# A change to a kernel

A Trainium2 kernel in Tile for eight cores. Each change is traced through the code before it is run; then its result is given, and at the end why.

## The inputs

From the reference program:

~~~python
D_MODEL = 1024
BATCH = 1
SEQ = 1024
DEPTH = 2
N_MIXERS = 2
N_ATTN_LAYERS = (DEPTH + 1) // 2
N_MLSTM_LAYERS = DEPTH // 2
ATTN_HEADS = 16
ATTN_HEAD_DIM = D_MODEL // ATTN_HEADS
DILATION_PATTERNS = ((128, 1), (512, 4), (2048, 16))
N_GROUPS = len(DILATION_PATTERNS)
ATTN_GROUP_WIDTH = ATTN_HEADS * ATTN_HEAD_DIM
ATTN_IN_WIDTH = 3 * N_GROUPS * ATTN_GROUP_WIDTH
REL_BUCKETS = 32
REL_MAX_DISTANCE = 2048
MLSTM_HEADS = 4
MLSTM_V_DIM = D_MODEL // MLSTM_HEADS
MLSTM_QK_DIM = MLSTM_V_DIM // 2
MLSTM_CHUNK = 64
CONV_WIDTH = 4
MLSTM_QK_WIDTH = 2 * MLSTM_HEADS * MLSTM_QK_DIM
MLSTM_VW = MLSTM_HEADS * MLSTM_V_DIM
MLSTM_IN_WIDTH = MLSTM_QK_WIDTH + MLSTM_VW + D_MODEL + 2 * MLSTM_HEADS
D_FF = 4 * D_MODEL
EPS = 1e-6
kernel_name = "hybrid_dilated_attn_mlstm_trunk"
_drawn_inputs = setup_float32
def setup_float32(seed: int = 0) -> dict:
    key = jax.random.key(0)
    ks = jax.random.split(key, 20)
    f32 = jnp.float32
    res_scale = (2.0 * DEPTH) ** -0.5
    nrm = lambda k, shape, sc: jax.random.normal(k, shape, f32) * sc
    f_bias = jnp.linspace(3.0, 6.0, MLSTM_HEADS, dtype=f32)
    gate_bias = jnp.concatenate([
        nrm(ks[9], (N_MLSTM_LAYERS, MLSTM_HEADS), 0.1),
        f_bias[None] + nrm(ks[10], (N_MLSTM_LAYERS, MLSTM_HEADS), 0.1)], axis=-1)
    return {
        "x": nrm(ks[0], (BATCH, SEQ, D_MODEL), 1.0),
        "mixer_norm": 1.0 + nrm(ks[1], (DEPTH, D_MODEL), 0.02),
        "mlp_norm": 1.0 + nrm(ks[2], (DEPTH, D_MODEL), 0.02),
        "rel_bias": nrm(ks[3], (REL_BUCKETS, N_GROUPS, ATTN_HEADS), 0.5),
        "attn_w_in": nrm(ks[4], (N_ATTN_LAYERS, D_MODEL, ATTN_IN_WIDTH), D_MODEL ** -0.5),
        "attn_q_gain": 1.0 + nrm(ks[5], (N_ATTN_LAYERS, N_GROUPS, ATTN_HEAD_DIM), 0.02),
        "attn_k_gain": 1.0 + nrm(ks[6], (N_ATTN_LAYERS, N_GROUPS, ATTN_HEAD_DIM), 0.02),
        "attn_w_out": nrm(ks[7], (N_ATTN_LAYERS, ATTN_GROUP_WIDTH, D_MODEL), ATTN_GROUP_WIDTH ** -0.5 * res_scale),
        "mlstm_w_in": nrm(ks[8], (N_MLSTM_LAYERS, D_MODEL, MLSTM_IN_WIDTH), D_MODEL ** -0.5),
        "mlstm_gate_bias": gate_bias,
        "mlstm_conv_w": nrm(ks[11], (N_MLSTM_LAYERS, CONV_WIDTH, MLSTM_QK_WIDTH), CONV_WIDTH ** -0.5),
        "mlstm_conv_b": nrm(ks[12], (N_MLSTM_LAYERS, MLSTM_QK_WIDTH), 0.02),
        "mlstm_out_gain": 1.0 + nrm(ks[13], (N_MLSTM_LAYERS, MLSTM_HEADS, MLSTM_V_DIM), 0.02),
        "mlstm_w_out": nrm(ks[14], (N_MLSTM_LAYERS, MLSTM_VW, D_MODEL), MLSTM_VW ** -0.5 * res_scale),
        "mlp_w_in": nrm(ks[15], (DEPTH, D_MODEL, D_FF), D_MODEL ** -0.5),
        "mlp_w_out": nrm(ks[16], (DEPTH, D_FF, D_MODEL), D_FF ** -0.5 * res_scale),
    }
def setup_float32(seed=0):
    import zlib
    import numpy as np
    out = dict(_drawn_inputs(seed))
    spreads = {}
    factors = {'mixer_norm': 7.587,
     'mlp_norm': 3.364,
     'attn_q_gain': 8.0,
     'attn_k_gain': 8.0,
     'mlstm_conv_b': 200.0,
     'mlstm_out_gain': 186.36}
    for name, (base, spread) in spreads.items():
        noise = np.random.default_rng([zlib.crc32(name.encode()), seed]).standard_normal(out[name].shape)
        drawn = base * np.exp(spread * noise) if base else spread * noise
        out[name] = __import__('jax').numpy.asarray(drawn.astype(out[name].dtype))
    for name, factor in factors.items():
        out[name] = (out[name] * factor).astype(out[name].dtype)
    return out
def setup_inputs():
    return {k: jnp.asarray(v).astype(jnp.bfloat16) for k, v in setup_float32(0).items()}
~~~

## The kernel

This version passes the check below. Parts that the changes do not touch are left out, as marked.

~~~python
import math
import numpy as np
import ml_dtypes
import concourse.bass as bass
from concourse import mybir
F16 = mybir.dt.float16
BF16 = mybir.dt.bfloat16
F32 = mybir.dt.float32
ACT = mybir.ActivationFunctionType
ALU = mybir.AluOpType
X = mybir.AxisListType.X
GROUPS = [list(range(8))]
# ... lines 13 to 19 stand in the diff
def _bucket(dist):
    d = np.maximum(dist.astype(np.float32), np.float32(1.0))
    large = 16 + (np.log(d / np.float32(16)) / np.float32(math.log(2048 / 16)) * np.float32(16)).astype(np.int32)
    large = np.minimum(large, 31)
    return np.where(dist < 16, dist, large)
def _consts(nc):
# ... lines 26 to 34 left out
    c["oneb"] = np.ones((128, 128)).astype(b16)
    c["blk16"] = blk.astype(f16)
    c["negm"] = np.where(np.triu(np.ones((128, 128))) > 0, 0.0, NEG).astype(f32)
    e2 = np.zeros((128, 8, 128))
    for b in range(8):
        e2[8 + b, b, :64] = -1
        e2[b, b, 64:] = -1
    c["e2"] = e2.reshape(128, 1024).astype(b16)
    oh = np.zeros((33, 6, 384))
    for g, (_, dil) in enumerate(PATTERNS):
        for u in range(384):
# ... lines 46 to 51 left out
            oh[:, g, u] = col
            oh[:, 3 + g, 383 - u] = col
    c["oh"] = oh.reshape(33, 6 * 384).astype(b16)
# ... lines 55 to 60 left out
    return {k: nc.inline_tensor(v, name="const_" + k) for k, v in c.items()}
class K:
    def __init__(self, tc, ins, outs):
        self.tc, self.nc, self.ins, self.out = tc, tc.nc, ins, outs[0]
# ... lines 65 to 71 stand in the diff
        else:
            self.nc.sync.dma_start(out=t[:].rearrange("p (a b) -> p a b", a=src.shape[1]), in_=src)
        return t
    def plan_ring(self):
        i = self.ins
        kp = lambda m: m.rearrange("(k p) n -> p k n", p=128)
        wo0 = i["attn_w_out"][0].rearrange("(R h i j) n -> h R i (j n)", R=8, h=2, i=16)
        wm, wo1 = i["mlstm_w_in"][0], i["mlstm_w_out"][0]
        w1 = lambda l: [kp(i["mlp_w_in"][l, :, c * 512:(c + 1) * 512]) for c in range(8)]
        w2r = [kp(i["mlp_w_out"][0, c * 512:(c + 1) * 512, :]) for c in range(8)]
# ... lines 82 to 93 stand in the diff
    def rstd(self, ss, n, pool, extra=None):
        nc = self.nc
        ln = pool.tile([128, 1], F32, name="nln", tag="nln", bufs=4)
        rs = pool.tile([128, 1], F32, name="nrs", tag="nrs", bufs=4)
        nc.scalar.activation(out=ln[:], in_=ss, func=ACT.Ln, scale=1.0 / n, bias=self.eps[:, 0:1])
        nc.scalar.activation(out=rs[:], in_=ln[:], func=ACT.Exp, scale=-0.5)
        if extra is not None:
            r2 = pool.tile([128, 1], F32, name="nrs2", tag="nrs2", bufs=4)
            nc.vector.tensor_scalar(out=r2[:], in0=rs[:], scalar1=extra, scalar2=None, op0=ALU.mult)
# ... lines 103 to 106 left out
    def accs(self, W, name):
        return [self.ps((128, n, W), F32, name) for _, n in self.groups(W)]
    def residual(self, g, acc, scale, xres, xnew):
        m0, n = g
        self.nc.vector.scalar_tensor_tensor(out=xnew[:, m0:m0 + n, :], in0=acc[:], scalar=scale, in1=xres[:, m0:m0 + n, :], op0=ALU.mult, op1=ALU.add)
    def norm(self, x, W, gcol, lnb, hT, mask=None):
        nc, p = self.nc, self.mp
        ssp = self.ps((128, W), F32, "ssp")
        gs = self.groups(W)
        for i, (m0, n) in enumerate(gs):
            sq = p.tile([128, 4, W], BF16, name="nsq", tag="nsq", bufs=3)
            nc.scalar.activation(out=sq[:, 0:n, :], in_=x[:, m0:m0 + n, :], func=ACT.Square)
            for m in range(n):
                nc.tensor.matmul(ssp[:], self.oneb[:], sq[:, m, :], start=(m0 + m == 0), stop=(m0 + m == 7))
        ln = p.tile([128, W], F32, name="nln", tag="nln2", bufs=1)
        nc.scalar.activation(out=ln[:], in_=ssp[:], func=ACT.Ln, scale=1.0 / 1024, bias=self.eps[:, 0:1])
        rs = p.tile([128, W], F32, name="nrs", tag="nrs2", bufs=1)
        nc.scalar.activation(out=rs[:], in_=ln[:], func=ACT.Exp, scale=-0.5, bias=lnb)
        if mask is not None:
            nc.vector.tensor_tensor(out=rs[:, 0:3], in0=rs[:, 0:3], in1=mask, op=ALU.mult)
        for k in range(8):
            nc.vector.scalar_tensor_tensor(out=hT[:, k, :], in0=x[:, k, :], scalar=self.vecT[:, gcol + k:gcol + k + 1], in1=rs[:], op0=ALU.mult, op1=ALU.mult)
    def mlp_up(self, hT, W):
        nc, p = self.nc, self.mp
        hid = p.tile([128, 32, W], F16, name="hid", tag="hid", bufs=1)
        for c in range(8):
            w = self.take(8)
            ac = [self.ps((128, 2, W), F32, "m1") for _ in range(2)]
# ... lines 135 to 143 left out
            for e in range(2):
                r = p.tile([128, 2, W], F16, name="mrelu", tag="mrelu", bufs=4)
                nc.scalar.activation(out=r[:], in_=ac[e][:], func=ACT.Relu)
                nc.vector.tensor_tensor(out=hid[:, c * 4 + e * 2:c * 4 + e * 2 + 2, :], in0=r[:], in1=r[:], op=ALU.mult)
        return hid
    def mlp0(self, hT, W, xres, xnew):
# ... lines 150 to 153 left out
        for c in range(8):
            w = self.take(4)
            order = [(f, m) for m in range(8) for f in range(4)] if c == 7 else [(f, m) for f in range(4) for m in range(8)]
            for f, m in order:
                gi = [i for i, (a, n) in enumerate(gs) if a <= m < a + n][0]
                nc.tensor.matmul(ac[gi][:, m - gs[gi][0], :], w[:, f, m * 128:(m + 1) * 128], hid[:, c * 4 + f, :], start=gi not in started, stop=(c == 7 and f == 3), skip_group_check=True)
                started.add(gi)
                if c == 7 and f == 3 and m == gs[gi][0] + gs[gi][1] - 1:
                    self.residual(gs[gi], ac[gi], 64.0, xres, xnew)
    def mlp1(self, hT, xres):
# ... lines 164 to 170 stand in the diff
                w = self.take(8)
                order = [(k, m) for m in range(4) for k in range(8)] if c == 3 else [(k, m) for k in range(8) for m in range(4)]
                for i, (k, m) in enumerate(order):
                    nc.tensor.matmul(ac[:, m, :], w[:, k, m * 128:(m + 1) * 128], hid[:, c * 8 + k, :], start=(c == 0 and i == 0), stop=(c == 3 and k == 7), skip_group_check=True)
            x4 = p.tile([128, 4, 128], BF16, name="x4", tag="x4", bufs=2)
            nc.vector.scalar_tensor_tensor(out=x4[:], in0=ac[:], scalar=64.0, in1=xres[:, n * 4:n * 4 + 4, :], op0=ALU.mult, op1=ALU.add)
            t = self.ps((128, 4, 128), BF16, "ftp")
# ... lines 178 to 182 left out
            with tc.collective(replica_groups=GROUPS, shared_outs=[fsb[:, n, :]], sems=1) as cc:
                (recv,) = cc.sems
                inc = cc.remote_dma_broadcast_einops(fsb[:, n, :], fo[n].rearrange("(q t) c -> q (t c)", q=16), remote_sem=recv, repeat="R q n -> S (R q) n")
                cc.wait_inc(recv, inc, acquire=[fsb[:, n, :]])
            nc.sync.dma_start(out=self.out[0, :, n * 512:(n + 1) * 512].rearrange("(p t) c -> p t c", t=8), in_=fsb[:, n, :].rearrange("p (t c) -> p t c", t=8))
    def attention(self):
        tc, nc, ins, ap = self.tc, self.nc, self.ins, self.ap
        pid = self.pid
        C = self.C
        x = ins["x"]
        qk = {}
        va = [ap.tile([128, 24, 128], F16, name=f"va{h}") for h in range(2)]
        ball = ap.tile([128, 12, 256], BF16, name="ball")
        for g in range(3):
            for w in range(2):
                for h in range(2):
                    qk[g, w, h] = ap.tile([128, 1024], F16, name=f"qk{g}{w}{h}")
        e2 = ap.tile([128, 8, 128], BF16, name="e2")
        oh = ap.tile([33, 6, 384], BF16, name="oh")
        rb = ap.tile([33, 6], BF16, name="rb")
        bp = tc.sbuf_pool(name="bp", bufs=1, reuse_waits="tile")
        bpool = bp.__enter__()
        wq = bpool.tile([128, 9, 8, 128], BF16, name="wq")
# ... lines 206 to 211 stand in the diff
            nc.sync.dma_start(out=xst[i][:], in_=x[0, i * 128:(i + 1) * 128, :])
        def loadw(b):
            nc.sync.dma_start(out=wq[:, b, :, :], in_=wsrc[:, b, :, bass.ds(pid, 1), :].rearrange("p k c n -> p k (c n)"))
        for i in range(4):
            loadx(i)
        for b in (0, 3):
            loadw(b)
        for i in range(4, 8):
# ... lines 220 to 244 stand in the diff
        def evict(k, half, t):
            o, g = xT[:, k, half * 512:(half + 1) * 512], self.vecT[:, k:k + 1]
            if k % 2 == 0:
                nc.scalar.activation(out=o, in_=t[:], func=ACT.Copy, scale=g)
            else:
                nc.vector.tensor_scalar(out=o, in0=t[:], scalar1=g, scalar2=None, op0=ALU.mult)
        def xtrans(t, k, i):
            nc.tensor.matmul(t[:, (i % 4) * 128:(i % 4 + 1) * 128], xst[i][:, k * 128:(k + 1) * 128], D[i][:], start=True, stop=True)
# ... lines 253 to 255 left out
        tiles = [self.ps(name="xtp") for _ in range(8)]
# ... lines 257 to 263 left out
        for g in range(3):
            for w in range(2):
                for h in range(2):
                    t = qk[g, w, h]
# ... lines 268 to 271 left out
        nc.gpsimd.memset(va[0][:, :, 64:128], 1.0)
        nc.gpsimd.memset(va[1][:, :, 0:64], 1.0)
        def perm(apx, g):
            return apx if g == 0 else apx.rearrange("p (i r) -> p r i", r=DIL[g])
        def dst(t, rows, g, half):
            if g == 0:
                return t[rows, half * 512:(half + 1) * 512]
            return t[rows, :].rearrange("p (r h i) -> p r h i", r=DIL[g], h=2)[:, :, half, :]
        sqp = tc.sbuf_pool(name="sqp", bufs=1, reuse_waits="tile")
        e1p = sqp.__enter__()
        pend = []
        def finish():
            if not pend:
                return
            g, w, half, acc, sq = pend.pop()
            sp = self.ps(name="ssps")
            nc.tensor.matmul(sp[:], self.blk16[:], sq[:], start=True, stop=True)
            rs = e1p.tile([128, 512], F32, name="qrs", tag="qrs", bufs=2)
            nc.scalar.activation(out=rs[:], in_=sp[:], func=ACT.Ln, scale=256.0 / 64, bias=self.eps[:, 0:1])
            nc.scalar.activation(out=rs[:], in_=rs[:], func=ACT.Exp, scale=-0.5)
            for h in range(2):
                r = slice(h * 64, h * 64 + 64)
                nc.vector.scalar_tensor_tensor(
                    out=dst(qk[g, w, h], r, g, half), in0=perm(acc[r, :], g), scalar=self.qkg[r, w * 3 + g:w * 3 + g + 1],
                    in1=perm(rs[r, :], g), op0=ALU.mult, op1=ALU.mult)
        def unit(g, w, half):
            acc = self.ps(name="qkps")
# ... lines 299 to 311 left out
        def vunit(g, b4):
            acc = self.ps((128, 4, 128), F32, "vps")
# ... lines 314 to 317 left out
            nc.vector.tensor_copy(out=va[0][:, o:o + 4, 0:64], in_=acc[:, :, 0:64])
            nc.scalar.copy(out=va[1][:, o:o + 4, 64:128], in_=acc[:, :, 64:128])
        m2s = {}
        def spass(g):
            m2 = ap.tile([128, 2, 8, 2], F32, name="m2", tag="m2", bufs=3)
            nc.gpsimd.memset(m2[:], NEG)
            m2s[g] = m2
            for h in range(2):
                q, kk = qk[g, 0, h], qk[g, 1, h]
                bS = ball[:, (g * 2 + h) * 2 + 1, :]
                if g < 2:
                    for u in range(4):
                        sp = self.ps((128, 4, 128), F32, "sps")
                        first = (u == 0) if g == 0 else True
                        for e in range(2):
                            b = u * 2 + e
                            qs = q[:, b * 128:(b + 1) * 128]
                            if first and e == 0:
                                o = sp[:, 1, :]
                                nc.tensor.matmul(o, self.idb[:], bS[:, 128:256], start=True, stop=False)
                                nc.tensor.matmul(o, qs, kk[:, b * 128:(b + 1) * 128], start=False, stop=True)
                            else:
                                o = sp[:, 2 * e:2 * e + 2, :].rearrange("p a b -> p (a b)")
                                nc.tensor.matmul(o, self.idb[:], bS, start=True, stop=False)
                                nc.tensor.matmul(o, qs, kk[:, (b - 1) * 128:(b + 1) * 128], start=False, stop=True)
                        s0 = 1 if first else 0
                        nc.vector.tensor_reduce(out=m2[:, h, u * 2:u * 2 + 2, :].rearrange("p a b -> p (a b)")[:, s0:4], in_=sp[:, s0:4, :], axis=X, op=ALU.max)
                else:
                    for u in range(2):
                        sp = self.ps((128, 4, 128), F32, "sps")
                        for e in range(4):
                            b = u * 4 + e
                            nc.tensor.matmul(sp[:, e, :], self.idb[:], bS[:, 128:256], start=True, stop=False)
                            nc.tensor.matmul(sp[:, e, :], q[:, b * 128:(b + 1) * 128], kk[:, b * 128:(b + 1) * 128], start=False, stop=True)
                        nc.vector.tensor_reduce(out=m2[:, h, u * 4:u * 4 + 4, 0], in_=sp[:], axis=X, op=ALU.max)
        mT = {}
        def mtrans(g):
            mx = ap.tile([128, 128], BF16, name="mx", tag="mx", bufs=3)
            nc.gpsimd.memset(mx[:], 0.0)
            m2 = m2s[g]
            nc.vector.tensor_tensor(out=mx[:, 0:16].rearrange("p (h b) -> p h b", h=2), in0=m2[:, :, :, 0], in1=m2[:, :, :, 1], op=ALU.max)
            tp = self.ps((128, 128), BF16, "mtp")
# ... lines 360 to 386 stand in the diff
        unit(1, 0, 0)
# ... lines 388 to 394 stand in the diff
        unit(0, 1, 1)
        unit(1, 0, 1)
        unit(1, 1, 1)
        spass(0)
        unit(2, 0, 1)
        unit(2, 1, 1)
# ... lines 401 to 443 stand in the diff
            pv = [self.ps(name="pv") for _ in range(2)]
            started = [False, False]
            def mm(bank, o, lhsT, rhs):
# ... lines 447 to 456 left out
            def pvs():
                g, un, pos, pt = queue.pop(0)
                for (kb, qb, nq), o0 in zip(un, pos):
                    vv = va[h][:, g * 8 + kb, :]
# ... lines 461 to 468 left out
                    else:
                        for half in range(2):
                            mm(half, pv[half][:].rearrange("p (i r) -> p r i", r=8)[:, qb, :], vv, pt[:, o0 + half * 64:o0 + half * 64 + 64])
            for g, un in units:
                q, kk = qk[g, 0, h], qk[g, 1, h]
                sp = self.ps(name="stps")
                off, pos = 0, []
                for (kb, qb, nq) in un:
                    n = nq * 128
                    o = sp[:, off:off + n]
                    nc.tensor.matmul(o, self.idb[:], ball[:, (g * 2 + h) * 2, 0:n], start=True, stop=False)
                    nc.tensor.matmul(o, kk[:, kb * 128:(kb + 1) * 128], q[:, qb * 128:qb * 128 + n], start=False, stop=True)
                    pos.append(off)
                    off += n
                pt = cpool.tile([128, 512], F16, name="pt", tag="pt", bufs=4)
                nc.scalar.activation(out=pt[:, 0:off], in_=sp[:, 0:off], func=ACT.Exp)
# ... lines 485 to 491 left out
            for half in range(2):
                rec = cpool.tile([128, 512], F32, name="rec", tag="rec", bufs=2)
                nc.scalar.activation(out=rec[nr, :], in_=pv[half][dr, :], func=ACT.Ln)
                nc.scalar.activation(out=rec[nr, :], in_=rec[nr, :], func=ACT.Exp, scale=-1.0)
                nc.vector.tensor_tensor(out=yw[nr, half * 4:half * 4 + 4, 3:131], in0=pv[half][nr, :].rearrange("p (a b) -> p a b", a=4),
                                        in1=rec[nr, :].rearrange("p (a b) -> p a b", a=4), op=ALU.mult)
# ... lines 498 to 500 left out
            ya = self.yall[h]
            with tc.collective(replica_groups=GROUPS, shared_outs=[ya[:]], sems=1) as cc:
                (recv,) = cc.sems
# ... lines 504 to 510 stand in the diff
        nc.vector.tensor_copy(out=self.x0T[:, :, 0:3], in_=th[:, :, 0:3])
        t = self.ps((128, 8, 128), BF16, "x0p")
# ... lines 513 to 518 stand in the diff
        for half in range(2):
            bc = []
            for g in range(3):
                t = self.ps(name="mbc")
                for bb in range(4):
                    if g == 0:
                        nc.tensor.matmul(t[:, bb * 128:(bb + 1) * 128], e2[:, half * 4 + bb, :], mT[g][:], start=True, stop=True)
                    elif g == 1:
                        nc.tensor.matmul(t[:, bb * 128:(bb + 1) * 128], e2[:, bb * 2 + half, :], mT[g][:], start=True, stop=True)
                    else:
                        for bx in (2 * bb, 2 * bb + 1):
                            nc.tensor.matmul(t[:, bx * 64:(bx + 1) * 64], e2[:, bx, :], mT[g][:, half * 64:(half + 1) * 64], start=True, stop=True)
                bc.append(t)
            res.append(bc)
        return res
    def make_vec(self):
        nc = self.nc
        t = self.ps((128, 128), BF16, "vecp")
        nc.tensor.transpose(t[:], self.vec[:], self.idb[:])
        nc.vector.tensor_copy(out=self.vecT[:], in_=t[:, 0:86])
        nc.vector.tensor_scalar(out=self.qkg[:, 0:3], in0=self.vecT[:, 80:83], scalar1=0.125, scalar2=None, op0=ALU.mult)
        nc.vector.tensor_copy(out=self.qkg[:, 3:6], in_=self.vecT[:, 83:86])
    def mlstm(self, x2, x3):
        tc, nc, ins, mp, pp = self.tc, self.nc, self.ins, self.mp, self.pp
        C = self.C
        hT = mp.tile([128, 8, 131], F16, name="hT", tag="hT", bufs=1)
        self.norm(x2, 131, 8, self.lnb[:, 0:1], hT, mask=self.cm[:, 16:19])
        qkp = mp.tile([128, 8, 131], F16, name="qkp")
        qks = mp.tile([128, 8, 128], F16, name="qks")
        def qkproj(t0):
            w = self.take(8)
            for t2 in range(2):
                acc = self.ps((128, 2, 131), F32, "qkps2")
# ... lines 552 to 555 left out
                (nc.scalar.copy if t2 else nc.vector.tensor_copy)(out=qkp[:, t0 + t2 * 2:t0 + t2 * 2 + 2, :], in_=acc[:])
        def conv(t0):
            cps = self.ps((128, 4, 128), F32, "cps")
# ... lines 559 to 563 left out
        gp = self.ps((128, 8), F32, "gps")
        for k in range(8):
            nc.tensor.matmul(gp[:], hT[:, k, 3:131], self.wg[:, k, :], start=(k == 0), stop=(k == 7))
        gt = mp.tile([128, 8], F32, name="gt")
        nc.vector.tensor_tensor(out=gt[:], in0=gp[:], in1=self.gb[:], op=ALU.add)
# ... lines 569 to 578 left out
        bps = self.ps((128, 8), F32, "bps2")
# ... lines 580 to 586 left out
        abp = self.ps((128, 4, 128), F32, "abp")
        for h in range(4):
            nc.vector.tensor_scalar(out=dg[:, h, :], in0=self.id32[:], scalar1=a[:, h:h + 1], scalar2=None, op0=ALU.mult)
            nc.tensor.matmul(abp[:, h, :], self.ones32[:], dg[:, h, :], start=True, stop=True)
        abc = mp.tile([128, 4, 128], F32, name="gabc")
        nc.scalar.copy(out=abc[:], in_=abp[:])
# ... lines 593 to 599 left out
        for h in range(4):
            nc.vector.scalar_tensor_tensor(out=ng[:, h, :], in0=gl[:, h, :], scalar=-1.0, in1=self.negm[:], op0=ALU.mult, op1=ALU.add)
            nc.scalar.activation(out=E[:, h, :], in_=ng[:, h, :], func=ACT.Exp, bias=a[:, h:h + 1])
            nc.vector.tensor_tensor_reduce(out=jk[:], in0=gl[:, h, :], in1=self.id32[:], scale=1.0, scalar=0.0, op0=ALU.mult, op1=ALU.add, accum_out=glt[:, h:h + 1])
# ... lines 604 to 615 left out
        vaug = mp.tile([128, 4, 257], F16, name="vaug")
        nc.gpsimd.memset(vaug[:, :, 256:257], 1.0)
        for n in range(2):
            acc = self.ps((128, 2, 256), F32, "vps2")
# ... lines 620 to 624 left out
        stx = mp.tile([128, 1028], F16, name="stx")
        kt = self.ps((128, 4, 128), F16, "ktp")
        kw = mp.tile([128, 4, 128], F16, name="kw")
        for h in range(4):
            nc.tensor.transpose(kt[:, h, :], qks[:, 4 + h, :], self.id16[:])
        for h in range(4):
            nc.vector.tensor_scalar(out=kw[:, h, :], in0=kt[:, h, :], scalar1=wse[:, h:h + 1], scalar2=None, op0=ALU.mult)
        for h in range(4):
            sps = self.ps((128, 257), F32, "stp")
            nc.tensor.matmul(sps[:], kw[:, h, :], vaug[:, h, :], start=True, stop=True)
            nc.scalar.activation(out=stx[:, h * 257:(h + 1) * 257], in_=sps[:], func=ACT.Copy, scale=1.0 / 16)
        sall = self.sall
        with tc.collective(replica_groups=GROUPS, shared_outs=[sall[:]], sems=1) as cc:
# ... lines 638 to 643 stand in the diff
        for n in range(2):
            acc = self.ps(name="ops")
            w = self.take(8)
            for k in range(8):
                nc.tensor.matmul(acc[:], hT[:, k, 3:131], w[:, k, :], start=(k == 0), stop=(k == 7))
            nc.scalar.activation(out=go[:, n * 512:(n + 1) * 512], in_=acc[:], func=ACT.Tanh, scale=0.5)
        sc = 128 ** -0.5
        st = self.ps((128, 4, 128), F32, "sint")
        W = mp.tile([128, 4, 128], F16, name="Wi")
        for h in range(4):
            nc.tensor.matmul(st[:, h, :], qks[:, 4 + h, :], qks[:, h, :], start=True, stop=True)
        nc.vector.scalar_tensor_tensor(out=W[:], in0=st[:], scalar=sc, in1=E[:], op0=ALU.mult, op1=ALU.mult)
        nl = mp.tile([128, 4, 257], F32, name="nl")
        for h in range(4):
# ... lines 658 to 663 stand in the diff
        nc.vector.tensor_copy(out=ABall[:], in_=abb[:])
        cm = self.cm
        boff = mp.tile([128, 9, 4], F32, name="boff")
        nc.vector.memset(boff[:, 0, :], 0.0)
        for r in range(7):
            nc.vector.tensor_tensor(out=boff[:, r + 1, :], in0=boff[:, r, :], in1=ABall[:, r, 4:8], op=ALU.add)
# ... lines 670 to 672 left out
        nc.vector.tensor_tensor(out=gam[:], in0=ga[:], in1=cm[:, 8:16].unsqueeze(2).to_broadcast([128, 8, 4]), op=ALU.add)
# ... lines 674 to 678 left out
        nc.vector.tensor_tensor(out=wd[:], in0=gam[:], in1=P[:].unsqueeze(1).to_broadcast([128, 8, 4]), op=ALU.subtract)
        wr = mp.tile([128, 8, 4], F32, name="gwr")
        nc.scalar.activation(out=wr[:], in_=wd[:], func=ACT.Exp)
        mb = mp.tile([128, 8, 4], F32, name="gmb")
        nc.vector.tensor_tensor(out=mb[:], in0=ABall[:, :, 4:8], in1=cm[:, 0:8].unsqueeze(2).to_broadcast([128, 8, 4]), op=ALU.mult)
        bo = mp.tile([128, 4], F32, name="gbo")
        nc.vector.tensor_reduce(out=bo[:], in_=mb[:].rearrange("p r h -> p h r"), axis=X, op=ALU.add)
        Pp = mp.tile([128, 4], F32, name="gPp")
        nc.vector.tensor_tensor(out=Pp[:], in0=P[:], in1=bo[:], op=ALU.add)
# ... lines 688 to 692 left out
        nc.vector.scalar_tensor_tensor(out=dd[:, 2, :], in0=b[:, 0:4], scalar=-1.0, in1=G[:], op0=ALU.mult, op1=ALU.subtract)
# ... lines 694 to 696 left out
        nc.vector.tensor_scalar(out=f2[:], in0=fe[:, 1, :], scalar1=16.0 * sc, scalar2=None, op0=ALU.mult)
        for h in range(4):
            nc.gpsimd.tensor_scalar(out=nl[:, h, :], in0=nl[:, h, :], scalar1=fe[:, 0, h:h + 1], scalar2=None, op0=ALU.mult)
        yt = mp.tile([128, 1024], F16, name="ym")
        for h in range(4):
            ip = self.ps((128, 257), F32, "ip")
            for r in range(7):
                qs = mp.tile([128, 128], F16, name="qsc", tag="qsc", bufs=8)
                nc.vector.tensor_scalar(out=qs[:], in0=qks[:, h, :], scalar1=wr[:, r, h:h + 1], scalar2=None, op0=ALU.mult)
                nc.tensor.matmul(ip[:], qs[:], sall[:, r, h * 257:(h + 1) * 257], start=(r == 0), stop=(r == 6))
            n = mp.tile([128, 257], F32, name="nn", tag="nn", bufs=2)
            nc.vector.scalar_tensor_tensor(out=n[:], in0=ip[:], scalar=f2[:, h:h + 1], in1=nl[:, h, :], op0=ALU.mult, op1=ALU.add)
# ... lines 709 to 714 left out
            ss = mp.tile([128, 1], F32, name="hss", tag="hss", bufs=2)
            j = mp.tile([128, 256], F32, name="hj", tag="hj", bufs=1)
            nc.scalar.activation(out=j[:], in_=n[:, 0:256], func=ACT.Square, scale=rd[:, 0:1], accum_out=ss[:])
            rs = self.rstd(ss[:], 256, mp)
            rr = mp.tile([128, 1], F32, name="rr", tag="rr", bufs=2)
            nc.vector.tensor_tensor(out=rr[:], in0=rd[:], in1=rs[:], op=ALU.mult)
            nc.gpsimd.tensor_scalar(out=go[:, h * 256:(h + 1) * 256], in0=go[:, h * 256:(h + 1) * 256], scalar1=1.0, scalar2=None, op0=ALU.add)
            nc.vector.scalar_tensor_tensor(out=yt[:, h * 256:(h + 1) * 256], in0=n[:, 0:256], scalar=rr[:, 0:1], in1=go[:, h * 256:(h + 1) * 256], op0=ALU.mult, op1=ALU.mult)
        yT = mp.tile([128, 8, 128], F16, name="yT2")
        for n in range(2):
            t = self.ps((128, 4, 128), F16, "ytp")
            for k in range(4):
                nc.tensor.transpose(t[:, k, :], yt[:, (n * 4 + k) * 128:(n * 4 + k + 1) * 128], self.id16[:])
            nc.vector.tensor_tensor(out=yT[:, n * 4:n * 4 + 4, :], in0=t[:], in1=self.og[:, n * 4:n * 4 + 4].unsqueeze(2).to_broadcast([128, 4, 128]), op=ALU.mult)
        for n in range(2):
            w = self.take(8)
            acc = self.ps((128, 4, 128), F32, "wo1p")
            for m in range(4):
                for j in range(8):
                    nc.tensor.matmul(acc[:, m, :], w[:, j, m * 128:(m + 1) * 128], yT[:, j, :], start=(j == 0), stop=(j == 7))
            nc.vector.tensor_tensor(out=x3[:, n * 4:n * 4 + 4, :], in0=acc[:], in1=x2[:, n * 4:n * 4 + 4, 3:131], op=ALU.add)
# ... lines 736 to 742 stand in the diff
            self.plan_ring()
            def const(name, shape, dt, key=None):
                t = pp.tile(shape, dt, name=name)
                nc.gpsimd.dma_start(out=t[:], in_=C[key or name][:, :])
                return t
            self.eps = pp.tile([128, 1], F32, name="eps")
            nc.vector.memset(self.eps[:], EPS)
            self.lnb = pp.tile([128, 2], F32, name="lnb")
            nc.vector.memset(self.lnb[:, 0:1], 0.0)
            nc.vector.memset(self.lnb[:, 1:2], math.log(0.125))
            self.vec = pp.tile([128, 128], BF16, name="vec")
            nc.vector.memset(self.vec[:], 0.0)
            self.vecT = pp.tile([128, 86], F32, name="vecT")
            self.qkg = pp.tile([128, 6], F32, name="qkg")
            def vload(r, src):
                nc.scalar.dma_start(out=self.vec[r:r + src.shape[0], 0:src.shape[1]], in_=src)
            self.id16 = const("id16", [128, 128], F16)
            self.idb = const("idb", [128, 128], BF16)
            rows = lambda a: a.rearrange("a (k p) -> (a k) p", p=128)
            vload(0, rows(ins["mixer_norm"][:, :]))
# ... lines 763 to 776 stand in the diff
                self.ap = ap
                self.attention()
            with tc.sbuf_pool(name="mp", bufs=1, reuse_waits="tile") as mp:
# ... lines 780 to 785 left out
                nc.sync.dma_start(out=self.cm[:], in_=C["cm"][bass.ds(pid, 1), :, :].rearrange("a b c -> (a b) c"))
                self.gb = mp.tile([128, 8], BF16, name="gbias")
                nc.gpsimd.dma_start(out=self.gb[:], in_=ins["mlstm_gate_bias"][0:1, :].to_broadcast([128, 8]))
                self.og = mp.tile([128, 8], F32, name="og")
                nc.gpsimd.tensor_scalar(out=self.og[:], in0=self.vecT[:, 72:80], scalar1=0.5, scalar2=None, op0=ALU.mult)
                self.cdiag = mp.tile([128, 8, 4, 128], BF16, name="cdiag")
                for t in range(8):
                    for j in range(4):
                        nc.gpsimd.tensor_scalar(out=self.cdiag[:, t, j, :], in0=self.idb[:], scalar1=self.vecT[:, 32 + j * 8 + t:33 + j * 8 + t], scalar2=None, op0=ALU.mult)
                x1 = mp.tile([128, 8, 131], F32, name="x1")
                x2 = mp.tile([128, 8, 131], F32, name="x2")
                self.ABr = mp.tile([1, 8, 8], F32, name="ABr")
                self.sall = mp.tile([128, 8, 1028], F16, name="sall")
                gs, ac = self.groups(131), self.accs(131, "op")
                started = set()
                for h in range(2):
                    w = self.take(4)
                    for m in range(8):
                        gi = [i for i, (a, n) in enumerate(gs) if a <= m < a + n][0]
                        for j in range(4):
                            nc.tensor.matmul(ac[gi][:, m - gs[gi][0], :], w[:, j, m * 128:(m + 1) * 128], self.yall[h][:, j * 131:(j + 1) * 131],
                                             start=gi not in started, stop=(h == 1 and j == 3), skip_group_check=True)
                            started.add(gi)
                        if h == 1 and m == gs[gi][0] + gs[gi][1] - 1:
                            self.residual(gs[gi], ac[gi], 1.0, self.x0T, x1)
                self.dbg("d_x1", x1)
                hT = mp.tile([128, 8, 131], F16, name="hT", tag="hT", bufs=1)
# ... lines 813 to 824 stand in the diff
        return t
    def dbg(self, name, t):
        if not DBG:
            return
        W = t.shape[2]
        d = self.nc.dram_tensor(name, [128, 8, W], F32)
        self.nc.gpsimd.dma_start(out=d[:, :, :], in_=t[:])
DBG = True
def kernel(tc, ins, outs):
    K(tc, ins, outs).build()
~~~

## The check

Each version is built for the chip and then run in the instruction-level simulator with its race detector on. The run must end, and the outputs must be finite and agree with the reference within bounds. A version can fail by a data race, a semaphore race, a deadlock, NaN or inf, wrong values, a read of memory that it has not written, or a refusal by the build. The simulator fills memory that was never written with NaN and refuses most reads of bytes that still belong to an earlier tile. Tile gives a tile its slot at its first write; tiles of one tag take their slots in the order in which the code first writes them, while other ready work may be reordered; a deadlock over slots is found when the kernel is built. The race detector takes semaphore waits and drains, with what follows from them, as order. Queue order serves between TensorE's matmuls and transposes, except in the row-tile case below; on another engine it does not order a compute instruction's write after an earlier compute instruction's read, whatever the distance. It also counts as data races, when nothing orders them, two engines on one PSUM bank and 32-partition quadrant, reads included; two matmuls from different row tiles of one tiling mode into one bank and quadrant; and two Pool instructions in which different Q7 cores both read or both write the same 16 partitions, the cores being counted from each operand's start partition. A wait on an engine's compute instruction covers its earlier compute instructions. Most reads of SBUF or PSUM bytes last written under another tensor's name are refused, padding included.

## Change 1, to the kernel above

~~~diff
--- before.py
+++ after.py
@@ -13,7 +13,7 @@
 NEG = -1.0e30
 EPS = 1e-6
 PATTERNS = ((128, 1), (512, 4), (2048, 16))
-NRING = 10
+NRING, NLATE, GATE = 10, 3, 27
 DIL = (1, 4, 8)
 def input_shard_spec():
     return {"rel_bias": (None, None, ("core_a", "core_b", "hbm"))}
@@ -65,7 +65,12 @@
     def ps(self, shape=(128, 512), dt=F32, name="ps"):
         return self.psum.tile(list(shape), dt, name=name, tag="b")
     def wchunk(self, src):
-        t = self.wp.tile([128, 4096], BF16, name="wch", tag="wch")
+        i = len(self.issued)
+        if i == GATE:
+            gd = self.nc.dram_tensor("gate_d", [1, 64], F16)
+            self.nc.sync.dma_start(out=gd[:, :], in_=self.sall[0:1, 0, 0:64])
+        pool = self.wp if i % (NRING + NLATE) < NRING else self.wp2
+        t = pool.tile([128, 4096], BF16, name="wch", tag="wch")
         if src.shape[0] == 8:
             for r in range(8):
                 self.nc.sync.dma_start(out=t[r * 16:(r + 1) * 16, :], in_=src[r])
@@ -82,12 +87,12 @@
         w2c = [kp(i["mlp_w_out"][1, c * 1024:(c + 1) * 1024, n * 512:(n + 1) * 512]) for n in range(2) for c in range(4)]
         self.ring = [wo0[0], wo0[1]] + w1(0) + w2r + [kp(wm[:, c * 512:(c + 1) * 512]) for c in (1, 2, 3, 0, 4, 5)] + \
                     [kp(wo1[:, c * 512:(c + 1) * 512]) for c in range(2)] + w1(1) + w2c
-        self.issued, self.taken = [], 0
+        self.issued, self.taken, self.gated = [], 0, True
     def issue(self, upto):
         while len(self.issued) < min(upto, len(self.ring)):
             self.issued.append(self.wchunk(self.ring[len(self.issued)]))
     def take(self, a):
-        self.issue(self.taken + NRING)
+        self.issue(min(self.taken + NRING + NLATE, GATE if self.gated else 99))
         t = self.issued[self.taken]
         self.taken += 1
         return t[:].rearrange("p (a b) -> p a b", a=a)
@@ -164,7 +169,7 @@
         tc, nc, p = self.tc, self.nc, self.mp
         hid = self.mlp_up(hT, 128)
         fo = nc.dram_tensor("fo", [2, 128, 512], BF16)
-        fsb = p.tile([128, 2, 4096], BF16, name="fsb")
+        fsb = self.sall[:].rearrange("p a b -> p (a b)")[:, 0:8192].bitcast(BF16).rearrange("p (a b) -> p a b", a=2)
         for n in range(2):
             ac = self.ps((128, 4, 128), F32, "m2f")
             for c in range(4):
@@ -206,6 +211,10 @@
         xT = bpool.tile([128, 8, 1024], F16, name="xT")
         e0 = tc.sbuf_pool(name="e0", bufs=1, reuse_waits="tile")
         ep = e0.__enter__()
+        nc.vector.memset(rb[:], 1.0)
+        nc.gpsimd.dma_start(out=rb[0:32, :], in_=ins["rel_bias"].rearrange("b g h -> b (g h)"))
+        nc.gpsimd.dma_start(out=oh[:].rearrange("p a b -> p (a b)"), in_=C["oh"][:, :])
+        self.late_consts()
         xst = [ep.tile([128, 1024], BF16, name=f"xst{i}") for i in range(8)]
         wsrc = ins["attn_w_in"][0].rearrange("(k p) (b c n) -> p b k c n", p=128, b=9, c=8)
         def loadx(i):
@@ -220,25 +229,29 @@
             loadx(i)
         for b in (1, 4, 2, 5, 6, 7, 8):
             loadw(b)
-        xown = self.pp.tile([128, 1024], BF16, name="xown")
-        xh = self.pp.tile([128, 1024], BF16, name="xh")
-        nc.gpsimd.memset(xh[:], 0.0)
-        nc.sync.dma_start(out=xown[:], in_=x[0, bass.ds(pid * 128, 128), :])
-        nc.sync.dma_start(out=xh[0:3, :], in_=x[0, bass.ds((pid * 128 + 1021) % 1024, 3), :])
+        rbb = ap.tile([33, 6, 128], BF16, name="rbb")
+        nc.vector.tensor_copy(out=rbb[:], in_=rb[:].unsqueeze(2).to_broadcast([33, 6, 128]))
+        bd = nc.dram_tensor("bias_d", [12, 128, 384], BF16)
+        for g in range(3):
+            tsb = ep.tile([128, 4, 384], BF16, name="tsb", tag="tsb", bufs=2)
+            for h in range(2):
+                for rev in range(2):
+                    t = self.ps((128, 384), F32, "bps")
+                    nc.tensor.matmul(t[:], rbb[:, g * 2 + h, :], oh[:, rev * 3 + g, :], start=True, stop=True)
+                    (nc.scalar.copy if rev else nc.vector.tensor_copy)(out=tsb[:, h * 2 + rev, :], in_=t[:])
+            nc.gpsimd.dma_start(out=bd[g * 4:g * 4 + 4, :, :].rearrange("a p n -> p a n"), in_=tsb[:])
+            for a in range(g * 4, g * 4 + 4):
+                off = a * 128 * 384 + (128 if a % 2 == 0 else 127)
+                nc.gpsimd.dma_start(out=ball[:, a, :], in_=bass.AP(bd, off, [[383, 128], [1, 256]]))
         self.issue(NRING)
-        nc.gpsimd.dma_start(out=oh[:].rearrange("p a b -> p (a b)"), in_=C["oh"][:, :])
-        nc.vector.memset(rb[:], 1.0)
-        nc.gpsimd.dma_start(out=rb[0:32, :], in_=ins["rel_bias"].rearrange("b g h -> b (g h)"))
         nc.gpsimd.dma_start(out=e2[:].rearrange("p a b -> p (a b)"), in_=C["e2"][:, :])
         D = {}
         def stats(i):
             ss = ep.tile([128, 1], F32, name="xss", tag="xss", bufs=4)
             if i % 2 == 0:
-                j = ep.tile([128, 1024], BF16, name="xjA", tag="xjA", bufs=1)
-                nc.scalar.activation(out=j[:], in_=xst[i][:], func=ACT.Square, accum_out=ss[:])
+                nc.scalar.activation(out=va[0][:, 0:8, :], in_=xst[i][:].rearrange("p (a b) -> p a b", a=8), func=ACT.Square, accum_out=ss[:])
             else:
-                j = ep.tile([128, 1024], BF16, name="xjB", tag="xjB", bufs=1)
-                nc.vector.tensor_tensor_reduce(out=j[:], in0=xst[i][:], in1=xst[i][:], scale=1.0, scalar=0.0, op0=ALU.mult, op1=ALU.add, accum_out=ss[:])
+                nc.vector.tensor_tensor_reduce(out=va[1][:, 0:8, :].rearrange("p a b -> p (a b)"), in0=xst[i][:], in1=xst[i][:], scale=1.0, scalar=0.0, op0=ALU.mult, op1=ALU.add, accum_out=ss[:])
             rs = self.rstd(ss[:], 1024, ep)
             D[i] = ep.tile([128, 128], F16, name="xD", tag="xD", bufs=8)
             nc.vector.tensor_scalar(out=D[i][:], in0=self.id16[:], scalar1=rs[:, 0:1], scalar2=None, op0=ALU.mult)
@@ -360,27 +373,35 @@
             nc.tensor.transpose(tp[:], mx[:], self.idb[:])
             mT[g] = ap.tile([128, 128], BF16, name="mt", tag="mt", bufs=3)
             nc.vector.tensor_copy(out=mT[g][:], in_=tp[:])
-        def bias_tables():
-            rbb = ap.tile([33, 6, 128], BF16, name="rbb")
-            nc.vector.tensor_copy(out=rbb[:], in_=rb[:].unsqueeze(2).to_broadcast([33, 6, 128]))
-            bd = nc.dram_tensor("bias_d", [12, 128, 384], BF16)
-            for g in range(3):
-                tsb = e1p.tile([128, 4, 384], BF16, name="tsb", tag="tsb", bufs=1)
-                for h in range(2):
-                    for rev in range(2):
-                        t = self.ps((128, 384), F32, "bps")
-                        nc.tensor.matmul(t[:], rbb[:, g * 2 + h, :], oh[:, rev * 3 + g, :], start=True, stop=True)
-                        (nc.scalar.copy if rev else nc.vector.tensor_copy)(out=tsb[:, h * 2 + rev, :], in_=t[:])
-                nc.gpsimd.dma_start(out=bd[g * 4:g * 4 + 4, :, :].rearrange("a p n -> p a n"), in_=tsb[:])
-                for a in range(g * 4, g * 4 + 4):
-                    off = a * 128 * 384 + (128 if a % 2 == 0 else 127)
-                    nc.gpsimd.dma_start(out=ball[:, a, :], in_=bass.AP(bd, off, [[383, 128], [1, 256]]))
         def xhalf1(ks):
             for k in ks:
                 t = self.ps(name="xtp1")
                 for i in range(4, 8):
                     xtrans(t, k, i)
                 evict(k, 1, t)
+        def jmax():
+            negM = e1p.tile([128, 1024], F16, name="negM")
+            for half in range(2):
+                bc = self.negb[half]
+                a0 = e1p.tile([128, 512], F32, name="ma", tag="qrs", bufs=2)
+                nc.scalar.copy(out=a0[:], in_=bc[0][:])
+                a1 = e1p.tile([128, 512], F32, name="mb", tag="qrs", bufs=2)
+                v4 = lambda t: t.rearrange("p (r i) -> p r i", r=4)
+                w4 = lambda t: t.rearrange("p (i r) -> p r i", r=4)
+                v8 = lambda t: t.rearrange("p (r i) -> p r i", r=8)
+                w8 = lambda t: t.rearrange("p (i r) -> p r i", r=8)
+                nc.vector.tensor_tensor(out=w4(a1[:]), in0=v4(bc[1][:]), in1=w4(a0[:]), op=ALU.min)
+                nc.vector.tensor_tensor(out=w8(negM[:, half * 512:(half + 1) * 512]), in0=v8(bc[2][:]), in1=w8(a1[:]), op=ALU.min)
+            for h in range(2):
+                for g in range(3):
+                    row = 64 if h == 0 else 0
+                    s = negM[row:row + 1, :]
+                    d = qk[g, 0, h][row:row + 1, :]
+                    if g > 0:
+                        s = s.rearrange("p (i r) -> p r i", r=DIL[g])
+                        d = d.rearrange("p (r i) -> p r i", r=DIL[g])
+                    eng = (nc.vector.tensor_copy, nc.scalar.copy, nc.gpsimd.tensor_copy)[g]
+                    eng(out=d, in_=s)
         unit(0, 0, 0)
         unit(0, 1, 0)
         xhalf1((0, 1, 2))
@@ -388,7 +409,6 @@
         xhalf1((3, 4, 5))
         unit(1, 1, 0)
         xhalf1((6, 7))
-        bias_tables()
         unit(2, 0, 0)
         unit(2, 1, 0)
         unit(0, 0, 1)
@@ -401,43 +421,30 @@
         mtrans(0)
         spass(1)
         finish()
+        spass(2)
         vunit(0, 0)
+        mtrans(1)
         vunit(0, 1)
-        spass(2)
         vunit(1, 0)
-        mtrans(1)
+        mtrans(2)
+        self.negb = self.maxcast(mT, e2)
+        jmax()
         vunit(1, 1)
-        mtrans(2)
         vunit(2, 0)
-        negb = self.maxcast(mT, e2)
         vunit(2, 1)
         sqp.__exit__(None, None, None)
         e0.__exit__(None, None, None)
         bp.__exit__(None, None, None)
+        self.wp2cm = tc.sbuf_pool(name="wp2", bufs=NLATE, side="right", reuse_waits="tile")
+        self.wp2 = self.wp2cm.__enter__()
+        self.issue(NRING + NLATE)
         cp = tc.sbuf_pool(name="cp", bufs=1, reuse_waits="tile")
         cpool = cp.__enter__()
-        negM = cpool.tile([128, 1024], F16, name="negM")
-        for half in range(2):
-            bc = negb[half]
-            a0 = cpool.tile([128, 512], F32, name="ma", tag="ma", bufs=2)
-            nc.scalar.copy(out=a0[:], in_=bc[0][:])
-            a1 = cpool.tile([128, 512], F32, name="mb", tag="mb", bufs=2)
-            v4 = lambda t: t.rearrange("p (r i) -> p r i", r=4)
-            w4 = lambda t: t.rearrange("p (i r) -> p r i", r=4)
-            v8 = lambda t: t.rearrange("p (r i) -> p r i", r=8)
-            w8 = lambda t: t.rearrange("p (i r) -> p r i", r=8)
-            nc.vector.tensor_tensor(out=w4(a1[:]), in0=v4(bc[1][:]), in1=w4(a0[:]), op=ALU.min)
-            nc.vector.tensor_tensor(out=w8(negM[:, half * 512:(half + 1) * 512]), in0=v8(bc[2][:]), in1=w8(a1[:]), op=ALU.min)
-        for h in range(2):
-            for g in range(3):
-                row = 64 if h == 0 else 0
-                s = negM[row:row + 1, :]
-                d = qk[g, 0, h][row:row + 1, :]
-                if g > 0:
-                    s = s.rearrange("p (i r) -> p r i", r=DIL[g])
-                    d = d.rearrange("p (r i) -> p r i", r=DIL[g])
-                eng = (nc.vector.tensor_copy, nc.scalar.copy, nc.gpsimd.tensor_copy)[g]
-                eng(out=d, in_=s)
+        xown = cpool.tile([128, 1024], BF16, name="xown")
+        xh = cpool.tile([128, 1024], BF16, name="xh")
+        nc.gpsimd.memset(xh[:], 0.0)
+        nc.gpsimd.dma_start(out=xown[:], in_=x[0, bass.ds(pid * 128, 128), :])
+        nc.gpsimd.dma_start(out=xh[0:3, :], in_=x[0, bass.ds((pid * 128 + 1021) % 1024, 3), :])
         yw = cpool.tile([128, 8, 131], F16, name="yw")
         yd = nc.dram_tensor("y_d", [2, 8, 64, 131], F16)
         for h in range(2):
@@ -504,7 +511,6 @@
                 inc = cc.remote_dma_broadcast_einops(ya[:], yd[h].rearrange("r (i j) t -> (r i) (j t)", j=4), remote_sem=recv,
                                                      rearrange="R (S i) n -> S (R i) n")
                 cc.wait_inc(recv, inc, acquire=[ya[:]])
-        cp.__exit__(None, None, None)
         th = self.ps((128, 8, 4), BF16, "x0h")
         for k in range(8):
             nc.tensor.matmul(th[:, k, 0:3], xh[:, k * 128:(k + 1) * 128], self.idb[:, 0:3], is_transpose=True, start=True, stop=True)
@@ -513,6 +519,7 @@
         for k in range(8):
             nc.tensor.transpose(t[:, k, :], xown[:, k * 128:(k + 1) * 128], self.idb[:])
         nc.vector.tensor_copy(out=self.x0T[:, :, 3:131], in_=t[:])
+        cp.__exit__(None, None, None)
     def maxcast(self, mT, e2):
         nc = self.nc
         res = []
@@ -638,6 +645,7 @@
             (recv,) = cc.sems
             inc = cc.remote_dma_broadcast_einops(sall[:], stx[:], remote_sem=recv, repeat="R p c -> S p R c")
             cc.wait_inc(recv, inc, acquire=[sall[:]])
+        self.gated = False
         qkproj(0)
         conv(0)
         go = mp.tile([128, 1024], F32, name="go")
@@ -658,6 +666,7 @@
             np_ = self.ps((128, 257), F32, "nlp")
             nc.tensor.matmul(np_[:], W[:, h, :], vaug[:, h, :], start=True, stop=True)
             nc.any.tensor_copy(out=nl[:, h, :], in_=np_[:])
+        nc.scalar.preload_act_table_set("natural_log_exp_and_others")
         abb = self.ps((128, 8, 8), F32, "abb")
         nc.tensor.matmul(abb[:].rearrange("p a b -> p (a b)"), self.ones32[0:1, :], ABr[:].rearrange("p a b -> p (a b)"), start=True, stop=True)
         ABall = mp.tile([128, 8, 8], F32, name="ABall")
@@ -736,7 +745,7 @@
     def build(self):
         tc, nc, ins = self.tc, self.nc, self.ins
         self.C = C = _consts(nc)
-        self.pid = pid = nc.sync.partition_id()
+        self.pid = pid = nc.partition_id()
         nc.scalar.preload_act_table_set("natural_log_exp_and_others")
         with tc.sbuf_pool(name="pp", bufs=1) as pp, tc.sbuf_pool(name="wp", bufs=NRING) as wp, tc.psum_pool(name="psum", bufs=8) as psum:
             self.pp, self.wp, self.psum = pp, wp, psum
@@ -763,14 +772,16 @@
             for hh in range(2):
                 for w, nm in enumerate(("attn_q_gain", "attn_k_gain")):
                     nc.scalar.dma_start(out=self.vec[80 + 3 * w:83 + 3 * w, hh * 64:hh * 64 + 64], in_=ins[nm][0])
-            self.blk16 = const("blk16", [128, 128], F16)
-            self.oneb = const("oneb", [128, 128], BF16)
             vload(16, rows(ins["mlp_norm"][:, :]))
             vload(32, rows(ins["mlstm_conv_w"][0]))
             vload(64, rows(ins["mlstm_conv_b"][:, :]))
             vload(72, rows(ins["mlstm_out_gain"].rearrange("a h v -> a (h v)")))
-            self.wg = pp.tile([128, 8, 8], BF16, name="wg")
-            nc.gpsimd.dma_start(out=self.wg[:], in_=ins["mlstm_w_in"][0, :, 3072:3080].rearrange("(k p) n -> p k n", p=128))
+            def late_consts():
+                self.blk16 = const("blk16", [128, 128], F16)
+                self.oneb = const("oneb", [128, 128], BF16)
+                self.wg = pp.tile([128, 8, 8], BF16, name="wg")
+                nc.gpsimd.dma_start(out=self.wg[:], in_=ins["mlstm_w_in"][0, :, 3072:3080].rearrange("(k p) n -> p k n", p=128))
+            self.late_consts = late_consts
             self.x0T = pp.tile([128, 8, 131], BF16, name="x0T")
             self.yall = [pp.tile([128, 4 * 131], F16, name=f"yall{h}") for h in range(2)]
             with tc.sbuf_pool(name="ap", bufs=1) as ap:
@@ -813,12 +824,13 @@
                 self.norm(x1, 131, 16, self.lnb[:, 1:2], hT)
                 self.mlp0(hT, 131, x1, x2)
                 self.dbg("d_x2", x2)
-                x3 = mp.tile([128, 8, 128], F32, name="x3")
+                x3 = x1[:, :, 0:128]
                 self.mlstm(x2, x3)
                 self.dbg("d_x3", x3)
                 hT = mp.tile([128, 8, 128], F16, name="hTf", tag="hTf", bufs=1)
                 self.norm(x3, 128, 24, self.lnb[:, 1:2], hT)
                 self.mlp1(hT, x3)
+            self.wp2cm.__exit__(None, None, None)
     def mconst(self, name, dt):
         t = self.mp.tile([128, 128], dt, name=name)
         self.nc.gpsimd.dma_start(out=t[:], in_=self.C[name][:, :])
~~~

### Trace

1. The hunks in order.
- `NRING, NLATE, GATE = 10, 3, 27`; `wchunk` gains a gate DMA from `sall` to `gate_d` and a second pool `wp2`.
- `plan_ring` and `take`: look-ahead of 13, capped at 27 while `gated`.
- `fsb` becomes a BF16 view of `sall`.
- `rb`, `oh` and `late_consts` load before `xst`; bias tables move to the front, with `tsb` in `ep`, two buffers.
- `stats` puts its junk squares in `va[0]`, `va[1]`.
- `jmax` moves into the `sqp` pool, tag `qrs`; `spass(2)` and the transposes move earlier.
- `wp2` opens on the right; `xown`, `xh` move to `cpool`, loaded and cleared by gpsimd; `cp` closes later.
- `gated = False`, one table preload, `nc.partition_id()`, `late_consts`, `x3` as a view of `x1`, exit of `wp2`.

2. Ring slots. `pool = self.wp if i % (NRING + NLATE) < NRING else self.wp2`: chunks 0..9 use `wp`, 10..12 `wp2`, 13..22 `wp`, 23..25 `wp2`, 26..35 `wp`, 36..38 `wp2`, 39..41 `wp`. Chunk i therefore reuses the slot of i−13. At `taken`=0 the limit is 13, already issued. At `taken`=1 chunk 13 follows chunk 0, whose matmuls were written before the second `take`. At `taken`=29 chunk 41 follows chunk 28, already used. No chunk waits on a later take.

3. Does the gate deadlock? The ring holds 2+8+8+6+2+8+8 = 42 chunks. Under the gate chunks 0..26 can be issued, while the mLSTM takes only from 18 on. `self.gated = False` stands after `cc.wait_inc(recv, inc, acquire=[sall[:]])`. Chunk 27 then makes the sync queue wait for `sall`, which depends on chunks below 27. The cap of 27 is met before the collective only if `taken` reaches 14 or more, and chunks below 27 are all issued. No cycle appears.

4. `fsb` over `sall`. `sall` holds 8·1028 = 8224 F16 elements; 8192 are viewed as BF16 [2, 4096], both formats two bytes wide. The name of the bytes stays `sall`. The earlier readers are the `ip` matmuls and the gate DMA; `shared_outs=[fsb[:, n, :]]` declares the peers' write on the same tile, so those readers are ordered through its access history. This closes as far as the printed lines go.

5. `x3 = x1[:, :, 0:128]`. The last reads of `x1` are `mlp0`'s residual and the debug DMA; `x3` is written at the end of `mlstm`. Tile tracks that write after read on one tile. Slices of the view in `norm` and `mlp1` are ordinary.

6. Front bias tables. `rb` is set to 1.0, then rows 0..31 are loaded, so row 32 is defined; `oh` is loaded before the matmuls. Each of twelve `bps` tiles is drained by one engine. `tsb` for g=2 reuses g=0's slot after its DMA. `ball` keeps the same offsets. Closed.

7. `stats` scratch. The squares are F16 and small for unit-normal `x`; `ss` is F32. Both outputs have 8·128 = 1024 elements. Stats calls are in left-out lines, but `xhalf1` needs `D[4]` to `D[7]` and the visible sequence after the memsets has none. The memsets rewrite the ones columns and six `vunit` calls cover 24 blocks with four each. No square survives.

8. Space in the attention peak, in bytes. `wp` 81920, `pp` about 6080, `ap` 53152, `bp` 18432+16384 = 34816, `e0` 16384+2048+6144+384 = 24960, `sqp` 4096+2048 = 6144 plus the `sq` tiles of a left-out line. The sum is 207072 plus `sq`, against about 208 KiB. The earlier version had 4096 for `xown`/`xh` in `pp`, 4096 of junk for 6144 of `tsb`, and 3072 of `tsb` for 2048 of `negM`: 3072 bytes more. It fits. Later, `wp2` adds 24576 after 59776 of `bp` and `e0` has gone.

9. `jmax` operands. Each `tensor_tensor` has one PSUM input and one SBUF input. `qrs` has two buffers: a0, a1, then half 1's a0 after the first min has read half 0's a0. Six `mbc` tiles fit eight PSUM slots. `spass(2)` precedes `jmax`, so writing the `qk` rows is ordered after its reads.

10. Pool neighbours of the `jmax` copies. With g=2 the engine is gpsimd: `row = 64 if h == 0 else 0`, so the h=0 copy has both operands starting at partition 64. Cores count from that start: core 0 reads and writes the group 64..79. Before it, the Pool memset of `mx` for g=2 writes 64..79 with core 4; does anything order the two? Memset `mx`, DVE max, PE transpose, `mT`, `maxcast`, DVE min, `negM`, Pool copy: every link is a wait, and it covers earlier Pool memsets. Closed.

11. After it comes the new `nc.gpsimd.memset(xh[:], 0.0)`, 128 partitions from 0: core 4 writes 64..79, a group core 0 wrote in the copy. Which wait separates them? The memset has no input. `xh` is a `cpool` tile; `cp` starts where `bp` started, and `xown`, `xh` (4096 bytes) lie within the 18432 bytes of `wq` if pools stack in order. With `reuse_waits="tile"` the memset waits for `wq`'s accessors, the last of them the `vunit(2, 1)` matmuls.

12. Does that PE work follow the Pool copy? `vunit` reads `xT` and `wq`, not `qk`; its PSUM slots are freed by ACT and DVE reads of `mbc` tiles and `va` evictions. DVE and ACT have their own copies (g=0, g=1) and wait on no Pool copy. The first consumers of `qk[2, 0, 0]`'s new row are the score matmuls, written after the memset. The copy's completion thus reaches nobody before the memset. The Trainium skill's GPSIMD engine reference says consecutive Pool instructions are not a barrier between the cores.

13. Was that pair ordered earlier? The old `xh` memset stood before the attention units, far ahead of `negM`, on the ordered side by step 10. The other visible Pool compute operations after the copies, such as `og`, lie in `mp`, past the score matmuls. So the new place creates the unordered pair. The h=1 copy, core 0 on 0..15, agrees with the memset's core 0.

14. Remaining places. `xown` and `xh` are consumed before the moved `cp.__exit__`. Rows past 3 of `xh` are zeroed first and the DMA's overlap is tracked. `pid` now serves gpsimd as well as sync. The added preload stands after `Tanh` and before the next `Exp`.

15. Weighing. Ring, gate, aliases, space and bias order all close. The one open pair is the Pool copy of `negM` row 64 against the memset of `xh`: two different cores write partitions 64..79 with no wait chain between them. It rests on the placement of `xh` over `wq` and on Tile adding no wait between disjoint Pool writes. A data race on Pool is the forecast, with doubt over the unseen placement.

Verdict before the run: it fails with a data race (chance of passing: 42 in 100).

### Result

The version passed the check.

## Why change 1 passed

A near version was refused by the build:

~~~text
ValueError: Not enough space for pool "sqp" with 16 kb per partition, max_allocated=0 in MemoryType.SB. There was 3.625 kb per partition left
Pool allocated at kernel.py:301
~~~

From that version to this one (the hunks that bear on the fault; 3 others are left out):

~~~diff
--- before.py
+++ after.py
@@ -244,9 +244,4 @@
                 off = a * 128 * 384 + (128 if a % 2 == 0 else 127)
                 nc.gpsimd.dma_start(out=ball[:, a, :], in_=bass.AP(bd, off, [[383, 128], [1, 256]]))
-        xown = self.pp.tile([128, 1024], BF16, name="xown")
-        xh = self.pp.tile([128, 1024], BF16, name="xh")
-        nc.gpsimd.memset(xh[:], 0.0)
-        nc.sync.dma_start(out=xown[:], in_=x[0, bass.ds(pid * 128, 128), :])
-        nc.sync.dma_start(out=xh[0:3, :], in_=x[0, bass.ds((pid * 128 + 1021) % 1024, 3), :])
         self.issue(NRING)
         nc.gpsimd.dma_start(out=e2[:].rearrange("p a b -> p (a b)"), in_=C["e2"][:, :])
@@ -255,9 +250,7 @@
             ss = ep.tile([128, 1], F32, name="xss", tag="xss", bufs=4)
             if i % 2 == 0:
-                j = ep.tile([128, 1024], BF16, name="xjA", tag="xjA", bufs=1)
-                nc.scalar.activation(out=j[:], in_=xst[i][:], func=ACT.Square, accum_out=ss[:])
+                nc.scalar.activation(out=va[0][:, 0:8, :], in_=xst[i][:].rearrange("p (a b) -> p a b", a=8), func=ACT.Square, accum_out=ss[:])
             else:
-                j = ep.tile([128, 1024], BF16, name="xjB", tag="xjB", bufs=1)
-                nc.vector.tensor_tensor_reduce(out=j[:], in0=xst[i][:], in1=xst[i][:], scale=1.0, scalar=0.0, op0=ALU.mult, op1=ALU.add, accum_out=ss[:])
+                nc.vector.tensor_tensor_reduce(out=va[1][:, 0:8, :].rearrange("p a b -> p (a b)"), in0=xst[i][:], in1=xst[i][:], scale=1.0, scalar=0.0, op0=ALU.mult, op1=ALU.add, accum_out=ss[:])
             rs = self.rstd(ss[:], 1024, ep)
             D[i] = ep.tile([128, 128], F16, name="xD", tag="xD", bufs=8)
@@ -391,7 +384,7 @@
             for half in range(2):
                 bc = self.negb[half]
-                a0 = e1p.tile([128, 512], F32, name="ma", tag="ma", bufs=2)
+                a0 = e1p.tile([128, 512], F32, name="ma", tag="qrs", bufs=2)
                 nc.scalar.copy(out=a0[:], in_=bc[0][:])
-                a1 = e1p.tile([128, 512], F32, name="mb", tag="mb", bufs=2)
+                a1 = e1p.tile([128, 512], F32, name="mb", tag="qrs", bufs=2)
                 v4 = lambda t: t.rearrange("p (r i) -> p r i", r=4)
                 w4 = lambda t: t.rearrange("p (i r) -> p r i", r=4)
@@ -448,4 +441,9 @@
         cp = tc.sbuf_pool(name="cp", bufs=1, reuse_waits="tile")
         cpool = cp.__enter__()
+        xown = cpool.tile([128, 1024], BF16, name="xown")
+        xh = cpool.tile([128, 1024], BF16, name="xh")
+        nc.gpsimd.memset(xh[:], 0.0)
+        nc.gpsimd.dma_start(out=xown[:], in_=x[0, bass.ds(pid * 128, 128), :])
+        nc.gpsimd.dma_start(out=xh[0:3, :], in_=x[0, bass.ds((pid * 128 + 1021) % 1024, 3), :])
         yw = cpool.tile([128, 8, 131], F16, name="yw")
         yd = nc.dram_tensor("y_d", [2, 8, 64, 131], F16)
@@ -514,5 +512,4 @@
                                                      rearrange="R (S i) n -> S (R i) n")
                 cc.wait_inc(recv, inc, acquire=[ya[:]])
-        cp.__exit__(None, None, None)
         th = self.ps((128, 8, 4), BF16, "x0h")
         for k in range(8):
@@ -523,4 +520,5 @@
             nc.tensor.transpose(t[:, k, :], xown[:, k * 128:(k + 1) * 128], self.idb[:])
         nc.vector.tensor_copy(out=self.x0T[:, :, 3:131], in_=t[:])
+        cp.__exit__(None, None, None)
     def maxcast(self, mT, e2):
         nc = self.nc
~~~

The place that the message names is SBUF when `sqp` opens. The near version's `sqp` holds `qrs`, `ma` and `mb` (two 2048-byte buffers each, 12288 bytes) and `negM` (2048). The message's 16 kb leaves 2048 for the unprinted `sq` tiles.

Only 3.625 kb was left. In the passing version `name="ma", tag="qrs"` and `name="mb", tag="qrs"` cut the pool to 8 kb, which alone would not fit. Squares written into `va[0]` and `va[1]` remove `xjA` and `xjB`, 4 kb from `ep`. Moving `xown` and `xh` from `pp` to `cpool` frees another 4 kb. Then 11.625 kb is left for 8 kb, with 3.625 kb spare. Dropping any one of the three savings leaves too little; those partial versions were not run.

The sharing is sound: half 1's `a0` takes half 0's `a0` slot after the first `min` has read it, and its `a1` follows the second `min`. The `va` scratch is later overwritten by the memsets and the `vunit` copies. `cp.__exit__` now follows the last reads of `xown` and `xh`. The deciding rule, that live pools must fit, comes from the message.

On a chip. No chip run of this version is shown, and a pass in the simulator leaves that open.

The trace in hindsight. Steps 12 and 13 went wrong, and step 15 ranked them first. Step 12 says "The copy's completion thus reaches nobody before the memset". That assumed where `xh` is placed, which tiles its reuse waits cover, and that no other wait reaches Pool, while step 15 itself calls the placement unseen. The Q7 count in step 10 is right, and the GPSIMD reference does say consecutive Pool instructions are not a barrier; by the check's rule an unordered pair would be a data race. The run reported none, so the claimed absence of order is not borne out; which edge orders the pair is not shown. The text supported an open question, not a forecast.

Step 8 visited the real risk and closed it. With the 2048 bytes of `sq` its sum is 209120, about 3,700 bytes spare; the message implies 3712. Its comparison with the earlier version, 3072 bytes, recounts correctly.

To carry over. When a change moves work into a pool that is nearly full, sum each tag's buffers with every pool live at that point, and check that each shared tag has a slot whose last use does not wait for the next tile's write. Do not forecast a Pool race from an assumed tile placement.
